# A change to a kernel

A Trainium2 kernel in raw Bass. Each change is traced through the code before it is run; then its result is given, and at the end why.

## The inputs

From the reference program:

~~~python
D_MODEL = 1024
BATCH = 1
SEQ = 512
DEPTH = 2
D_FF = 2816
EPS = 1e-6
FOURIER_GROUPS = 8
FOURIER_GROUP_DIM = 128
FOURIER_WIDTH = FOURIER_GROUPS * FOURIER_GROUP_DIM
DIL_PAIRS = ((128, 1), (512, 4), (2048, 16))
DIL_HEADS_PER_GROUP = 2
DIL_HEAD_DIM = 64
DIL_HEADS = DIL_HEADS_PER_GROUP * len(DIL_PAIRS)
DIL_WIDTH = DIL_HEADS * DIL_HEAD_DIM
DIL_OUT_WIDTH = DIL_HEADS_PER_GROUP * DIL_HEAD_DIM
DIFF_HEADS = 4
DIFF_HEAD_DIM = 64
DIFF_QK_WIDTH = DIFF_HEADS * 2 * DIFF_HEAD_DIM
DIFF_V_DIM = 2 * DIFF_HEAD_DIM
DIFF_V_WIDTH = DIFF_HEADS * DIFF_V_DIM
SUBLN_EPS = 1e-5
Q_BLOCK = 128
IN_WIDTH = FOURIER_WIDTH + 3 * DIL_WIDTH + 2 * DIFF_QK_WIDTH + DIFF_V_WIDTH
N_BRANCHES = 3
NUM_BUCKETS = 32
MAX_DISTANCE = 1024
N_BIAS_HEADS = DIL_HEADS + DIFF_HEADS
NEG_INF = -1e30
DEPTH_2 = 1
MEM_LEN = 256
ATTN_HEADS = 8
ATTN_KV_HEADS = 2
ATTN_HEAD_DIM = 64
ATTN_GROUP = ATTN_HEADS // ATTN_KV_HEADS
WINDOW = 128
ATTN_BLOCK = 128
ROPE_THETA = 10000.0
DN_HEADS = 4
def setup_inputs(seed=0):
    out = dict(first_inputs(seed))
    for name, value in second_inputs(seed + 1).items():
        if name != "x":
            out[name + "_2"] = value
    return out
def setup_inputs(seed=0):
    import zlib
    import numpy as np
    out = dict(_drawn_inputs(seed))
    spreads = {}
    factors = {'b_gate': 7.071,
     'g_dn_out_2': 4.432,
     'attn_sink_2': 8.0,
     'g_mix_post_2': 3.453,
     'g_cross_pre_2': 4.494,
     'g_mem_2': 2.917,
     'g_cross_post_2': 13.168,
     'g_ffn_pre_2': 11.047,
     'g_ffn_post_2': 22.847}
    for name, (base, spread) in spreads.items():
        noise = np.random.default_rng([zlib.crc32(name.encode()), seed]).standard_normal(out[name].shape)
        drawn = base * np.exp(spread * noise) if base else spread * noise
        out[name] = __import__('jax').numpy.asarray(drawn.astype(out[name].dtype))
    for name, factor in factors.items():
        out[name] = (out[name] * factor).astype(out[name].dtype)
    return out
~~~

## The kernel

This version passes the check below. Parts that the changes do not touch are left out, as marked.

~~~python
from contextlib import ExitStack, contextmanager
import numpy as np
import concourse.bass as bass
from concourse import mybir
F32 = mybir.dt.float32
F32R = mybir.dt.float32r
I32 = mybir.dt.int32
ALU = mybir.AluOpType
ACT = mybir.ActivationFunctionType
AX = mybir.AxisListType
ds = bass.ds
P = 128
S = 512
D = 1024
# ... lines 15 to 21 left out
def tile(t, k, n=S):
    if isinstance(k, int):
        return t[:, k, 0:n]
    return t[:, ds(k, 1), 0:n].rearrange("p o n -> p (o n)")
class Count:
# ... lines 27 to 31 left out
    def now(self, key):
        value = self.n.get(key, self.first.get(key, 0))
        for reg, per in self.loops:
            if per.get(key, 0):
                value = reg * per[key] + value
        return value
    def up(self, key, by=1):
        self.n[key] = self.n.get(key, self.first.get(key, 0)) + by
        return by
    def next(self, key, by=1):
        self.up(key, by)
        return self.now(key)
    def take(self, key):
        value = self.now(key)
        self.up(key)
        return value
# ... lines 48 to 72 left out
ACC_BEFORE = KT + 3 * KT * LAYERS
# ... lines 74 to 80 stand in the diff
VEC = {0: (0, 1024), 1: (1024, 384), 2: (1408, 256), 3: (1664, 256)}
VEC_COLS = 1920
HEAD_OF = [6, 7, 8, 9, 0, 1, 2, 3, 4, 5]
# ... lines 84 to 106 stand in the diff
    n = np.abs(rel)
    far = np.floor(8 + np.log(np.maximum(n, 1) / 8) / np.log(1024 / 8) * 8).astype(int)
    return np.where(rel > 0, 16, 0) + np.where(n < 8, n, np.minimum(far, 15))
def constants():
# ... lines 111 to 113 left out
    j = np.arange(EVEN)
    even = 2 * np.pi * (k[:, None] * 2 * j[None, :] % S) / S
    odd = 2 * np.pi * (k[:, None] * (2 * j[None, :P] + 1) % S) / S
# ... lines 117 to 127 stand in the diff
    i, j = k[:, None], k[None, :]
    incl = np.where(j >= i, 0, -1e30)
    level = [(i // (2 * b) == j // (2 * b)) & (i % (2 * b) >= b) & (j % (2 * b) < b) for b in (1, 2, 4, 8, 16, 32, 64)]
    corners = lambda m: np.concatenate([m[a:a + 64, a:a + 64] for a in (0, 64)])
# ... lines 132 to 137 left out
    rows = np.zeros((P, 8 * P))
# ... lines 139 to 142 left out
def column_major(v):
    return v.reshape(-1, P).T
def weight_jobs(w):
    k, m = w.shape
# ... lines 147 to 152 stand in the diff
        cols = slice(f0 * P, (f0 + n) * P)
        pair = np.stack([weight_jobs(gate[:, cols]), weight_jobs(up[:, cols])], 1)
        out += [pair.reshape(-1, P, D), weight_jobs(down[cols])]
        f0 += n
    return out
def build(nc, jobs, x_in, small_in, mem_in, pos_in, vec_in, lam_in, dft_in, eye_in,
          window_in, chunk_in, swap_in, rows8_in, out):
    NJ = jobs.shape[0]
    with ExitStack() as ctx:
        def sb(name, shape, dt=F32):
            return ctx.enter_context(nc.sbuf_tensor(name, shape, dt))
        def sem(name):
            return ctx.enter_context(nc.semaphore(name))
# ... lines 166 to 171 left out
        m_hi = sb("m_hi", [P, KT, S], F32R)
        m_lo = sb("m_lo", [P, KT, S], F32R)
        T = sb("T", [P, 8, S])
        gr, sg, ur, hf, xsq, acc, std = (T[:, i] for i in range(7))
        rs = sb("rs", [P, S])
        ones = sb("ones", [P, P])
        pt = sb("pt", [P, 30, S])
        tab = sb("tab", [P, BIAS_COLS])
        eye = sb("eye", [P, P])
# ... lines 181 to 188 left out
        ex = sb("ex", [P, 7, S])
        banks = ctx.enter_context(nc.psum_tensor("ps", [P, 8, S], F32))
        ps = [banks[:, i] for i in range(8)]
        x_in_part = [sem(f"x_in_part{i}") for i in range(4)]
        raw_full = [[sem(f"raw_full{i}_half{half}") for half in range(2)] for i in range(2)]
        hi_done = [sem(f"hi_done{i}") for i in range(2)]
        job_half = [sem(f"job_half{i}") for i in range(2)]
# ... lines 196 to 201 stand in the diff
            sc_full sc_free max_done exp_done prob_done tr_full tr_copied pv_full pv_copied ut_full
            ut_copied rows_full rows_copied mixw_exp mixw_done shares_stored shares_in oT_done total_done
            x_done tab2_in rope_full rope_done conv_done conv_silu rows_step gain_squared angles_ready
# ... lines 205 to 208 left out
        (loaded, mixer_in, tile_squared, par_ready, tab_full, silu_done, h_done,
# ... lines 210 to 217 left out
         query_norms, tokens_full, tokens_kept, lam_in_done, lam_full) = [sem(n) for n in names.split()]
        lane_names = """rows_in cross_full chunk_terms decay_done next_ready level_full turn_copied level_done
            gates_done values_ready keys_ready weights_ready query_out chunk_full y_copied outputs_done
            state_done rest_done"""
# ... lines 222 to 230 stand in the diff
        flat = pt[:, :, :].rearrange("p a n -> p (a n)")
        ident = eye[:, 0:P]
        QB, KB, VB, QC, KC, VC = 8, 11, 14, 17, 21, 25
        OC_OF = (18, 19, 20, 16)
        MIX = 12
# ... lines 236 to 246 stand in the diff
        rows_m = flat[0:2, KB * S:(KB + 3) * S].rearrange("p (g n) -> p g n", g=3)
# ... lines 248 to 265 left out
        cos, sin = tabt[:, 4], tabt[:, 5]
# ... lines 267 to 327 left out
        CORNERS = (slice(0, 64), slice(64, 128))
# ... lines 329 to 545 left out
        def _(pe):
# ... lines 547 to 555 left out
            def product(s, bank, hi, lo, ks, ready=None, n=S, stat=False):
                for k in ks:
# ... lines 558 to 567 left out
                    if stat == "tiles":
                        pe.wait_ge(tile_squared, c.next("tile_squared"))
                        mm = pe.matmul(ps[7][:, :], ones[:, :], T[:, k], start=k == 0, stop=k == KT - 1)
                        if k == KT - 1:
                            mm.then_inc(stat_done, c.up("stat"))
                return last
            def half_job(s, half, hi, lo, ready):
# ... lines 575 to 583 stand in the diff
                    last = pe.matmul(ps[s][:, :], w_hi[:, s, w], lo[:, k], start=False, stop=k == KT - 1)
# ... lines 585 to 588 left out
            def part_of_job(s, hi, lo, ks, ready=None, n=KT):
                if 0 in ks:
                    pe.wait_ge(evac[s], c.take(f"evac{s}"))
                for k in ks:
                    if k in (0, KT // 2):
                        pe.wait_ge(lo_done[s], c.next(f"lo{s}"))
                    if ready:
                        pe.wait_ge(ready[0], ready[1] + (k + 1))
# ... lines 597 to 668 left out
            def ffn(late=False, by_tokens=False):
                ready = (u_ready, c.now("u"))
                c.up("u", 16 if by_tokens else 8)
                for part, n in enumerate(FF_PARTS):
# ... lines 673 to 689 left out
                    with c.loop(pe, 2 if by_tokens and part == 2 else 3, PJOB):
                        job(0, m_hi, m_lo, range(n))
                        job(1, m_hi, m_lo, range(n))
                    if by_tokens and part == 2:
# ... lines 694 to 705 stand in the diff
                    else:
                        c.up("rows_copied")
                    for r in range(4):
                        mm = pe.transpose(ps[6 if i == 1 else 7][0:2, r * P:r * P + P], (nmax if i < 3 else total)[:, i % 3, r], ident)
                    mm.then_inc(rows_full, c.up("rows_full"))
# ... lines 711 to 723 stand in the diff
                    if g < 5:
# ... lines 725 to 727 left out
                    if 1 <= g <= 4:
                        pe.wait_ge(vt_done, c.take("vt_done"))
# ... lines 730 to 746 stand in the diff
                    src = flat[:, (VB * S - 64 + r * P):(VB * S + 64 + r * P)] if g == 0 else tokens(r, pt[:, VB + g])
# ... lines 748 to 750 left out
                mm.then_inc(vt_full, c.up("vt_full"))
# ... lines 752 to 764 left out
            def dilated(g):
                v_tiles(g)
                v = pt[:, VB + g].rearrange("p (t n) -> p t n", t=4)
                for h in range(2):
                    free = c.take("sc_free")
# ... lines 770 to 799 left out
            def dense():
                c.up("exp", 16)
                def scores(u):
                    h, r = 3 - u // 4, u % 4
                    free = c.take("sc_free")
# ... lines 805 to 812 left out
                def transposes(u):
                    pe.wait_ge(prob_done, c.next("prob"))
                    pe.wait_ge(tr_copied, c.take("tr_copied"))
                    for k in range(4):
                        mm = pe.transpose(ps[4][:, k * P:k * P + P], T[:, 7, k * P:k * P + P], ident)
                    mm.then_inc(tr_full, c.up("tr_full"))
                def values(u):
                    pe.wait_ge(tr_copied, c.now("tr_copied"))
                    pe.wait_ge(pv_copied, c.take("pv_copied"))
# ... lines 822 to 824 left out
                    mm.then_inc(pv_full, c.up("pv_full"))
                scores(0)
# ... lines 827 to 833 stand in the diff
                        scores(u + 2)
                        scores(u + 3)
                    half_job(u // 2 % 2, u % 2, m_hi, m_lo, ready=(m_ready, c.now("m")) if u < 2 else None)
                    if u == 0:
# ... lines 838 to 844 stand in the diff
                    pe.wait_ge(oT_done, c.next("oT_done"))
                    free = c.take("ut_copied")
                    if h >= 2:
                        pe.wait_ge(ut_copied, free - 1)
                        pe.wait_ge(m_ready, c.now("m") + h)
                    for r in range(4):
                        mm = pe.transpose(ps[7 - h % 2][:, r * P:r * P + P], pt[:, OC_OF[h], r * P:r * P + P], ident)
                    mm.then_inc(ut_full, c.up("ut_full"))
            def mixers():
                ready = (u_ready, c.now("u"))
# ... lines 855 to 866 left out
                with c.loop(pe, 4, PJOB):
                    for s in range(2):
                        pe.wait_ge(evac[s], c.take(f"evac{s}"))
                        ready = (m_ready, c.now("m")) if s == 0 else None
# ... lines 871 to 881 left out
            def second():
                ready = (u_ready, c.now("u"))
# ... lines 884 to 927 left out
                job(0, m_hi, m_lo, ready=(m_ready, m0), stat="tiles")
# ... lines 929 to 1009 left out
            def delta_net():
                free = c.now("ut_copied")
# ... lines 1012 to 1174 left out
            def new_part(d, s, m):
                nt, xc, level = four(LANE[d][0]), LANE[d][2][:, 0:256], lane_bank(d, "level")
                pe.wait_ge(level_done[d], inverse_count(s, m - 1))
                if m < 6:
                    for t in range(2):
                        for b in range(2):
                            for p in range(2):
                                h, rows = 2 * t + p, CORNERS[b]
# ... lines 1183 to 1219 left out
            def update(d, s, m):
# ... lines 1221 to 1223 left out
                if m < 6:
                    for t in range(2):
                        for p in range(2):
                            for b in range(2):
                                rows, at = CORNERS[p], (2 * b + t) * 64
# ... lines 1229 to 1250 left out
            def cross():
                ready = (u_ready, c.now("u"))
# ... lines 1253 to 1266 left out
                for h in range(4):
# ... lines 1268 to 1286 left out
                    for f in range(2):
                        for t in range(2):
                            mm = pe.matmul(ps[5 + f][:, :], vm(2 * h + f, t), T[:, 2 + t], start=t == 0, stop=t == 1)
                        if f or h == 3:
                            mm.then_inc(pv_full, c.up("pv_full"))
# ... lines 1292 to 1301 left out
            second()
# ... lines 1303 to 1312 stand in the diff
                    act.wait_ge(job_half[s], c.take(f"half{s}"))
                else:
                    act.wait_ge(raw_full[s][1], c.now(f"raw{s}"))
                    act.wait_ge(job_done[s], c.take(f"slot{s}"))
                act.activation(w_hi[:, s, half_of(half)], raw[:, s, half_of(half)], ACT.Copy).then_inc(hi_done[s], 1)
# ... lines 1318 to 1323 left out
            def prepare(k, gain, ready, n=S, weight=1.0):
                act.wait_ge(*ready)
# ... lines 1326 to 1339 left out
                act.activation(tile(m_hi, k), hf if src is None else src, ACT.Copy).then_inc(m_hi_done, c.up("m_hi"))
# ... lines 1341 to 1347 left out
            def ffn(before, finish, pumped=False, late=False):
                for part, n in enumerate(FF_PARTS):
                    ahead = int(part == 0 and late)
# ... lines 1351 to 1388 left out
            def residual_tiles(gain):
                residual_tile(0, 0, gain)
                with c.loop(act, 3, {**AJOB, "square": 2, "u_hi": 2}) as i:
                    pump(1)
                    residual_tile(1, i * 2 + 1, gain)
                    pump(0)
# ... lines 1395 to 1426 stand in the diff
                    pump(1)
                    act.wait_ge(max_done, c.next("max"))
                    e = T[:, 0:2].rearrange("p a n -> p (a n)")[:, 0:n]
                    act.activation(e, e, ACT.Exp).then_inc(exp_done, c.up("exp"))
# ... lines 1431 to 1435 left out
                    act.wait_ge(tr_full, c.next("tr_full"))
                    if g == 0:
                        act.activation(T[:, 3], ps[6][:, :], ACT.Copy)
                    act.activation(T[:, 2], ps[4][:, :], ACT.Copy).then_inc(tr_copied, c.up("tr_copied"))
# ... lines 1440 to 1445 left out
            def dilated_row(i):
                g, rows = i % 3, rows_m if i < 3 else rows_z
                act.wait_ge(rows_full, c.next("rows_full"))
                act.activation(natural(g, rows[:, g]), grouped(g, ps[6 if i == 1 else 7][0:2, :]), ACT.Copy).then_inc(rows_copied, c.up("rows_copied"))
            def mix_exp():
                act.wait_ge(max_done, c.next("max"))
                act.activation(rows_m, rows_m, ACT.Exp).then_inc(mixw_exp, c.up("mixw"))
            def dense():
                def exps(u):
                    act.wait_ge(max_done, c.next("max"))
                    b = u % 2
                    for m in range(2):
                        e = T[:, 2 * b + m]
                        ins = act.activation(e, e, ACT.Exp, scale=-1.0, bias=stats[:, 48 + 2 * b + m:49 + 2 * b + m],
# ... lines 1460 to 1469 stand in the diff
                    act.wait_ge(tr_full, c.next("tr_full"))
                    act.activation(T[:, 4 + u % 2], ps[4][:, :], ACT.Copy).then_inc(tr_copied, c.up("tr_copied"))
                    split(1 - u // 2 % 2, u % 2)
                    if u % 2:
# ... lines 1474 to 1479 stand in the diff
                    act.wait_ge(pv_full, c.next("pv_full"))
                    share = inverse_sums(u)[:, 0:1]
                    act.activation(pt[:, OC_OF[3 - u // 4], (u % 4) * P:(u % 4) * P + P], ps[5][:, 0:P], ACT.Copy, scale=share)
                    act.activation(T[:, 6, 0:P], ps[5][:, 0:P], ACT.Square, scale=share,
                                   accum_out=stats[:, 64 + u:65 + u]).then_inc(pv_copied, c.up("pv_copied"))
                    act.wait_ge(pv_copied, c.now("pv_copied"))
                    if u == 7:
                        act.wait_ge(mixw_done, c.next("mixd"))
                        act.dma_start(share_dram, rows_m.rearrange("p g n -> p (g n)")).then_inc(shares_stored, c.up("stored", 16))
                    if u == 9:
                        act.wait_ge(shares_stored, c.now("stored"))
                        for h in range(2):
                            act.dma_start(shares[64 * h:64 * h + 64].rearrange("p g n -> p (g n)"),
                                          bass.AP(share_dram.tensor, h * 3 * S, [[0, 64], [1, 3 * S]])).then_inc(shares_in, c.up("shares", 16))
# ... lines 1494 to 1499 left out
                    act.activation(tile(m_hi, 1 + h), ps[7 - h % 2][:, :], ACT.Copy, scale=subln).then_inc(m_hi_done, c.up("m_hi"))
                    act.sem_inc(ut_copied, c.up("ut_copied"))
# ... lines 1502 to 1513 left out
                                  bass.AP(vec_in.tensor, start, [[1, P], [1, BIAS_N[i]]])).then_inc(tab_full, c.up("tab", 16))
# ... lines 1515 to 1744 left out
                    act.activation(tile(m_hi, f), ps[7 - f % 2][:, :], ACT.Copy).then_inc(m_hi_done, c.up("m_hi"))
# ... lines 1746 to 1963 left out
        def _(dve):
            c = Count(FIRST, inner_loops)
            dve.memset(ones[:, :], 1.0)
# ... lines 1967 to 1973 stand in the diff
            dve.memset(eps[:, 0:1], EPS)
# ... lines 1975 to 1987 left out
                dve.tensor_tensor(acc[:, 0:n], acc[:, 0:n], xsq[:, 0:n], ALU.add).then_inc(acc_step, c.up("acc"))
# ... lines 1989 to 2022 left out
            def ffn(gain, late=False):
                reciprocal_rms()
                for part, n in enumerate(FF_PARTS):
# ... lines 2026 to 2033 left out
                                residual(s, i * 2 + s, 0.5)
# ... lines 2035 to 2046 stand in the diff
                    if g == 3:
# ... lines 2048 to 2050 left out
            def fold(a, half, out):
                dve.tensor_copy(half[:, 0:HALF:2 * P], a[:, 0:HALF:2 * P])
                dve.tensor_tensor(half[:, 1:2 * P], a[:, 1:2 * P], a[:, S - 1:2 * P:-1], ALU.add)
                step(dve.tensor_tensor(half[:, HALF:S], a[:, 1:2 * P], a[:, S - 1:2 * P:-1], ALU.subtract))
                dve.tensor_tensor(out[:, 0:P], half[:, 0:P], half[:, 2 * P:P:-1], ALU.add)
                dve.tensor_tensor(out[:, P:2 * P], half[:, 0:P], half[:, 2 * P:P:-1], ALU.subtract)
# ... lines 2057 to 2077 stand in the diff
                    dve.tensor_copy(pt[:, 29, 0:P], ps[6][:, 0:P])
                dve.tensor_copy(pt[:, VB + g], ps[5][:, :]).then_inc(vt_done, c.up("vt_done"))
# ... lines 2080 to 2082 left out
                for h in range(2):
                    dve.wait_ge(sc_full, c.next("sc_full"))
                    if h:
                        dve.wait_ge(tr_full, c.now("tr_full"))
# ... lines 2087 to 2103 left out
                    dve.tensor_reduce(total[:, g, :, h], l4, AX.X, ALU.add).then_inc(total_done, c.up("total"))
# ... lines 2105 to 2130 left out
                    dve.tensor_tensor(rows_m[:, 2], rows_m[:, 2], shared, ALU.mult).then_inc(mixw_done, c.up("mixw"))
# ... lines 2132 to 2140 left out
            def dense():
                def logits(u):
# ... lines 2143 to 2149 left out
                    dve.sem_inc(logits_ready, c.up("logits_ready"))
# ... lines 2151 to 2155 left out
                    dve.sem_inc(sc_free, c.up("sc_free"))
                def probabilities(u):
                    b = u % 2
                    dve.wait_ge(exp_done, c.next("exp"))
                    if u:
                        dve.wait_ge(prob_done, c.now("prob"))
                        dve.wait_ge(tr_full, c.next("tr_full"))
                    shares, ratio = inverse_sums(u), stats[:, 62:63]
                    step(dve.reciprocal(shares, stats[:, 52 + 2 * b:54 + 2 * b]))
                    step(dve.scalar_tensor_tensor(out=ratio, in0=stats[:, 52 + 2 * b:53 + 2 * b], scalar=par[:, 49:50], in1=shares[:, 1:2],
                                                  op0=ALU.mult, op1=ALU.mult))
# ... lines 2167 to 2177 stand in the diff
                    if u < 16:
# ... lines 2179 to 2201 left out
                    dve.tensor_tensor(o, o, stats[:, 92 - 4 * h:96 - 4 * h, None].broadcast_to([P, 4, P]), ALU.mult).then_inc(oT_done, c.up("oT_done"))
# ... lines 2203 to 2279 left out
                dve.tensor_tensor(acc[:, cs], acc[:, cs], xsq[:, cs], ALU.add).then_inc(acc_step, c.up("acc"))
# ... lines 2281 to 2300 left out
                dve.tensor_tensor(acc, acc, xsq, ALU.add).then_inc(acc_step, c.up("acc"))
# ... lines 2302 to 2348 left out
                        dve.tensor_copy(pt[:, AV], ps[6][:, :]).then_inc(vt_done, c.up("vt_done"))
# ... lines 2350 to 2435 left out
                dve.tensor_tensor(tile_of, tile_of, turned_part, ALU.add).then_inc(rope_done, c.up("rope_done"))
                dve.wait_ge(rope_done, c.now("rope_done"))
            def window_attention():
# ... lines 2439 to 2456 left out
                def shares(u):
# ... lines 2458 to 2470 left out
                z, e, ahead, back = T[0:8, 6], ktok[0:8, 0], ktok[0:8, 1], ktok[0:8, 2]
# ... lines 2472 to 2658 left out
                    dve.tensor_tensor(o, o, stats[:, 16 + 4 * r:20 + 4 * r, None].broadcast_to([P, 4, P]), ALU.mult).then_inc(oT_done, c.up("oT_done"))
# ... lines 2660 to 2752 left out
                    dve.sem_inc(pv_copied, c.up("pv_copied"))
# ... lines 2754 to 2760 left out
                        dve.sem_inc(sc_free, c.up("sc_free"))
                        step(dve.reciprocal(share, stats[:, 52:54]))
                        p = T[:, 0].rearrange("p (q n) -> p q n", q=2)
                        dve.tensor_tensor(p, p, share[:, :, None].broadcast_to([P, 2, 256]), ALU.mult).then_inc(prob_done, c.up("prob"))
# ... lines 2765 to 2781 left out
                dve.tensor_tensor(acc, acc, first_square[:, k], ALU.add).then_inc(acc_step, c.up("acc"))
# ... lines 2783 to 2804 left out
def bias_rows(rel_bias):
    rows = []
    for kind, (at, size) in VEC.items():
# ... lines 2808 to 2812 left out
def arrays_of(i):
    jobs = []
    for l in range(LAYERS):
        jobs += ffn_jobs(i["w_ffn1_gate"][l], i["w_ffn1_up"][l], i["w_ffn1_down"][l])
# ... lines 2817 to 2823 stand in the diff
        jobs += ffn_jobs(i["w_ffn2_gate"][l], i["w_ffn2_up"][l], i["w_ffn2_down"][l])
    w = i["w_in_2"][0]
    heads = w[:, :512].reshape(D, 2, 4, 64).transpose(0, 2, 1, 3).reshape(D, 512)
# ... lines 2827 to 2878 left out
~~~

## The check

Each version is built for the chip and then run in the instruction-level simulator with its race detector on. The run must end, and the outputs must be finite and agree with the reference within bounds. A version can fail by a data race, a semaphore race, a deadlock, NaN or inf, wrong values, a read of memory that it has not written, or a refusal by the build. The simulator fills memory that was never written with NaN and refuses most reads of bytes that still belong to an earlier tile.

## Change 1, to the kernel above

~~~diff
--- before.py
+++ after.py
@@ -74,7 +74,8 @@
 TWO_PI = (6.28125, 1.93500518798828125e-3, 3.0199159819567e-7)
 HALF = S // 2 + 1
 EVEN = P + 1
-DFT_COLS = 2 * P + 2 * HALF + 8 * EVEN
+FREQ = P // 2
+DFT_COLS = 2 * FREQ + 1 + 2 * HALF + EVEN
 BIAS_N = [896] * 4 + [256] * 2 + [128] * 4
 BIAS_AT = [sum(BIAS_N[:i]) for i in range(10)]
 BIAS_COLS = sum(BIAS_N)
@@ -84,23 +85,23 @@
 KIND_OF = [0, 0, 0, 0, 1, 1, 2, 2, 3, 3]
 PER = {
     "pe": {
-        "u": 24, "lo0": 214, "evac0": 107, "acc": 24, "stat": 3, "job0": 107, "lo1": 214, "evac1": 107, "job1": 107, "m": 65,
+        "u": 24, "lo0": 214, "evac0": 107, "acc": 24, "stat": 3, "job0": 107, "lo1": 214, "evac1": 107, "job1": 107, "m": 66,
         "vt_done": 7, "vt_full": 7, "sc_free": 22, "sc_full": 22, "exp": 22, "tr_copied": 22, "tr_full": 22, "pv_copied": 22,
-        "pv_full": 22, "ut_copied": 4, "ut_full": 4, "total": 6, "rows_copied": 6, "rows_full": 6, "tab": 176, "z_act": 8,
-        "z_full": 8, "y_done": 8, "pq": 8, "prob": 16, "oT_done": 4,
+        "pv_full": 22, "ut_copied": 4, "ut_full": 4, "total": 6, "rows_copied": 6, "rows_full": 6, "tab": 176, "z_act": 4,
+        "z_full": 4, "y_done": 5, "pq": 5, "placed": 64, "prob": 16, "oT_done": 4,
         "folded": 8, "middle": 1,
     },
     "act": {
         "square": 24, "u_hi": 24, "raw0": 1712, "slot0": 107, "half0": 107, "raw1": 1712, "slot1": 107, "half1": 107, "stat": 3, "std": 4, "evac0": 107,
-        "silu": 68, "job0": 107, "h": 53, "y_done": 8, "m_hi": 65, "job1": 107, "evac1": 107, "m": 65, "tab": 176, "max": 23, "exp": 22,
+        "silu": 68, "job0": 107, "h": 53, "y_done": 5, "m_hi": 66, "job1": 107, "evac1": 107, "m": 66, "tab": 176, "max": 23, "exp": 22,
         "tr_full": 22, "tr_copied": 22, "pv_full": 22, "pv_copied": 22, "ut_full": 4, "ut_copied": 4, "rows_full": 6,
-        "rows_copied": 6, "z_full": 8, "z_act": 8, "pq": 8, "q_copied": 8, "mixw": 1, "mixd": 1, "stored": 16, "shares": 32, "middle": 1,
+        "rows_copied": 6, "z_full": 4, "z_act": 4, "pq": 5, "q_copied": 4, "placed": 64, "mixw": 1, "mixd": 1, "stored": 16, "shares": 32,
     },
     "dve": {
         "dve": 93, "square": 24, "acc": 24, "u_hi": 24, "u": 24, "std": 4, "job0": 107, "evac0": 107, "job1": 107,
-        "evac1": 107, "silu": 68, "h": 53, "m_hi": 65, "m": 65, "tab": 176, "vt_full": 7, "vt_done": 7, "sc_full": 22,
-        "sc_free": 22, "max": 23, "exp": 22, "total": 6, "tr_full": 22, "q_copied": 8, "folded": 8, "pq": 8,
-        "y_done": 8, "rows": 6, "mixe": 1, "mixw": 1, "shares": 32, "prob": 16, "oT_done": 4, "pv_full": 22, "logits_ready": 16,
+        "evac1": 107, "silu": 68, "h": 53, "m_hi": 66, "m": 66, "tab": 176, "vt_full": 7, "vt_done": 7, "sc_full": 22,
+        "sc_free": 22, "max": 23, "exp": 22, "total": 6, "tr_full": 22, "q_copied": 4, "folded": 8, "pq": 5, "middle": 1,
+        "y_done": 5, "rows": 6, "mixe": 1, "mixw": 1, "shares": 32, "prob": 16, "oT_done": 4, "pv_full": 22, "logits_ready": 16,
     },
 }
 def bucket(rel):
@@ -117,11 +118,9 @@
     even_sin, odd_sin = np.sin(even), np.sin(odd)
     even_sin[:, [0, P]] = 0
     odd_sin[0] = 1 - 2 * (j[:P] % 2)
-    middle = np.zeros((P, 8, EVEN))
-    for g in range(8):
-        middle[g, g] = 1 - 2 * (j % 2)
-    c["dft"] = np.concatenate([np.cos(a) / 256, np.sin(a) / 256, np.cos(even), np.cos(odd), even_sin, odd_sin,
-                               middle.reshape(P, -1)], 1)
+    signs = np.broadcast_to(1 - 2 * (j % 2), (P, EVEN))
+    c["dft"] = np.concatenate([np.cos(a[:, :FREQ + 1]) / 256, np.sin(a[:, :FREQ]) / 256, np.cos(even), np.cos(odd),
+                               even_sin, odd_sin, signs], 1)
     c["eye"] = np.eye(P)
     w = np.arange(3 * P)
     c["window"] = np.where(abs(w[None, :] - P - k[:, None]) <= P, 0, -1e30)
@@ -147,6 +146,11 @@
     out = np.zeros((m // P, P, KT * P), np.float32)
     out[:, :, :k] = w.reshape(k // P, P, m // P, P).transpose(2, 1, 0, 3).reshape(m // P, P, k)
     return out
+def mirrored_rows(w):
+    groups = w.reshape(8, P, D)
+    back = np.zeros((8, FREQ, D), np.float32)
+    back[:, 0], back[:, 1:] = groups[:, FREQ], groups[:, :FREQ:-1]
+    return np.concatenate([groups[:, :FREQ].reshape(-1, D), back.reshape(-1, D)])
 def ffn_jobs(gate, up, down):
     out, f0 = [], 0
     for n in FF_PARTS:
@@ -196,6 +200,7 @@
         lo_done = [sem(f"lo_done{i}") for i in range(2)]
         job_done = [sem(f"job_done{i}") for i in range(2)]
         evac = [sem(f"evac{i}") for i in range(2)]
+        placed = sem("placed")
         names = """loaded mixer_in tile_squared par_ready tab_full silu_done h_done
             m_hi_done m_ready square_done acc_step u_hi_done u_ready stat_done std_done dve_step act_step
             out_done z_full z_act folded middle_full middle_copied pq_full q_copied y_done vt_full vt_done
@@ -222,9 +227,9 @@
         (rows_in, cross_full, chunk_terms, decay_done, next_ready, level_full, turn_copied, level_done, gates_done,
          values_ready, keys_ready, weights_ready, query_out, chunk_full, y_copied, outputs_done, state_done, rest_done) = [[sem(f"{n}{d}") for d in range(2)] for n in lane_names.split()]
         FIRST = {k + str(i): 1 for k in ("job", "slot", "half", "evac") for i in range(2)}
-        FIRST |= {k: 1 for k in ("q_copied", "vt_done", "sc_free", "tr_copied", "pv_copied",
+        FIRST |= {k: 1 for k in ("z_act", "vt_done", "sc_free", "tr_copied", "pv_copied",
                                  "ut_copied", "oT_done")}
-        FIRST |= {"lo0": 2, "lo1": 2, "rope_done": 2, "rows_copied": 2, "z_act": 2, "y_done": 2}
+        FIRST |= {"lo0": 2, "lo1": 2, "rope_done": 2, "rows_copied": 2}
         JOB = {f"{k}{s}": 1 for k in ("job", "evac") for s in range(2)}
         PJOB = {**JOB, "lo0": 2, "lo1": 2}
         AJOB = {**JOB, "raw0": 16, "raw1": 16, "slot0": 1, "slot1": 1, "half0": 1, "half1": 1}
@@ -236,11 +241,18 @@
         MIX_PART = 14
         YB, YC = 8, 16
         SCORES = (2, 6)
-        dft_c, dft_s = tab[:, 0:P], tab[:, P:2 * P]
-        cos_even, cos_odd = tab[:, 2 * P:2 * P + EVEN], tab[:, 2 * P + EVEN:2 * P + HALF]
-        sin_even, sin_odd = tab[:, 2 * P + HALF:2 * P + HALF + EVEN], tab[:, 2 * P + HALF + EVEN:2 * P + 2 * HALF]
-        middle_of = tab[0:8, 2 * P + 2 * HALF:DFT_COLS].rearrange("p (g n) -> p g n", g=8)
-        middle = T[0:8, 5, 0:P]
+        dft_c, dft_s = tab[:, 0:FREQ + 1], tab[:, FREQ + 1:P + 1]
+        cos_even, cos_odd = tab[:, P + 1:P + 1 + EVEN], tab[:, P + 1 + EVEN:P + 1 + HALF]
+        sin_even, sin_odd = tab[:, P + 1 + HALF:P + 1 + HALF + EVEN], tab[:, P + 1 + HALF + EVEN:P + 1 + 2 * HALF]
+        signs = tab[0:8, P + 1 + 2 * HALF:DFT_COLS]
+        z_cos, z_sin = T[:, 0, 0:2 * P], T[:, 1, 0:2 * P]
+        z_highest = T[:, 4, 0:16]
+        middle, middle_highest = T[0:8, 5], T[0:8, 4, 16:24]
+        sines = T[:, 6, 0:S - HALF]
+        mixed_rows = T[:, 2:4].rearrange("p a n -> p (a n)")
+        ahead, back = mixed_rows[:, 0:S], mixed_rows[:, S:0:-1]
+        highest = T[0:8, 7]
+        highest_hi, highest_lo = ex[0:8, 0].bitcast(F32R), ex[0:8, 1].bitcast(F32R)
         shares = pt[:, KB:KB + 3]
         nmax = stats[:, 0:24].rearrange("p (g t h) -> p g t h", g=3, t=4)
         total = stats[:, 24:48].rearrange("p (g t h) -> p g t h", g=3, t=4)
@@ -575,9 +587,11 @@
                 if half == 0:
                     pe.wait_ge(evac[s], c.take(f"evac{s}"))
                 pe.wait_ge(lo_done[s], c.next(f"lo{s}"))
+                if ready and half == 1:
+                    pe.wait_ge(placed, c.next("placed", 64))
                 for k in range(half * KT // 2, (half + 1) * KT // 2):
                     if ready:
-                        pe.wait_ge(ready[0], ready[1] + (k + 1))
+                        pe.wait_ge(ready[0], ready[1] + (2 * k + 1 if k < 4 else 2 * k - 6))
                     w = slice(k * P, k * P + P)
                     pe.matmul(ps[s][:, :], w_hi[:, s, w], hi[:, k], start=k == 0, stop=False)
                     pe.matmul(ps[s][:, :], w_lo[:, s, w], hi[:, k], start=False, stop=False)
@@ -694,12 +708,35 @@
                         last_pair(m_hi, m_lo)
                     c.up("m", n)
             def fourier():
-                def along_channels(g):
-                    pe.wait_ge(z_act, c.take("z_act") - 1)
-                    for part in range(4):
-                        mm = pe.matmul(ps[2 + g % 2][:, part * P:part * P + P], pt[:, g, part * P:part * P + P],
-                                       dft_c if part < 2 else dft_s, start=True, stop=True)
+                def along_channels(j):
+                    pe.wait_ge(z_act, c.take("z_act"))
+                    for part in range(2):
+                        for e in range(2):
+                            at = (2 * part + e) * (FREQ + 1)
+                            pe.matmul(ps[2][:, at:at + FREQ + 1], pt[:, 2 * j + e, part * P:part * P + P], dft_c, start=True, stop=True)
+                    for part in range(2):
+                        for e in range(2):
+                            at = (2 * part + e) * FREQ
+                            mm = pe.matmul(ps[3][:, at:at + FREQ], pt[:, 2 * j + e, (2 + part) * P:(3 + part) * P], dft_s, start=True, stop=True)
                     mm.then_inc(z_full, c.up("z_full"))
+                def along_tokens(j):
+                    p = ps[4 + j % 2]
+                    pe.wait_ge(z_act, c.now("z_act"))
+                    if j == 0:
+                        pe.wait_ge(middle_copied, c.next("middle"))
+                    elif j >= 2:
+                        pe.wait_ge(y_done, c.now("y_done") + (j - 1))
+                    pe.matmul(p[:, 0:EVEN], z_cos[:, 0:P], cos_even, start=True, stop=False)
+                    pe.matmul(p[:, 0:EVEN], middle[:, j * P:j * P + P], signs, start=False, stop=True)
+                    pe.matmul(p[:, EVEN:HALF], z_cos[:, P:2 * P], cos_odd, start=True, stop=True)
+                    pe.matmul(p[:, HALF:HALF + P - 1], z_sin[:, 0:P], sin_even[:, 1:P], start=True, stop=True)
+                    pe.matmul(p[:, HALF + P - 1:S], z_sin[:, P:2 * P], sin_odd, start=True, stop=True).then_inc(pq_full, c.up("pq"))
+                def highest_along_tokens():
+                    p = ps[4][0:8]
+                    pe.wait_ge(y_done, c.now("y_done") + 3)
+                    pe.matmul(p[:, 0:EVEN], z_highest[:, 0:8], cos_even, start=True, stop=False)
+                    pe.matmul(p[:, 0:EVEN], middle_highest, signs, start=False, stop=True)
+                    pe.matmul(p[:, EVEN:HALF], z_highest[:, 8:16], cos_odd, start=True, stop=True).then_inc(pq_full, c.up("pq"))
                 def dilated_row(i):
                     if i >= 2:
                         pe.wait_ge(rows_copied, c.take("rows_copied"))
@@ -711,13 +748,13 @@
                 pe.wait_ge(tab_full, c.next("tab", 128))
                 c.up("tab", 48)
                 pe.wait_ge(folded, c.next("folded", 8))
-                pe.matmul(ps[5][0:8, 0:P], pt[:, 0:8, 2 * P:2 * P + 1].rearrange("p g n -> p (g n)"), dft_c, start=True,
+                pe.matmul(ps[5][0:8, 0:FREQ + 1], pt[:, 0:8, 2 * P:2 * P + 1].rearrange("p g n -> p (g n)"), dft_c, start=True,
                           stop=True).then_inc(middle_full, 1)
                 pe.wait_ge(total_done, c.next("total", 6))
                 along_channels(0)
                 for g in range(8):
-                    if g < 7:
-                        along_channels(g + 1)
+                    if g in (1, 3, 5):
+                        along_channels(g // 2 + 1)
                     if g == 0:
                         pe.wait_ge(pv_copied, c.now("pv_copied"))
                         dilated_row(0)
@@ -730,17 +767,9 @@
                         for r in range(4):
                             mm = pe.transpose(ps[6][:, r * P:r * P + P], pt[:, VC + g - 1, r * P:r * P + P], ident)
                         mm.then_inc(vt_full, c.up("vt_full"))
-                    z = T[:, g % 2].rearrange("p (t n) -> p t n", t=4)
-                    pe.wait_ge(z_act, c.now("z_act") - (1 if g < 7 else 0))
-                    pe.wait_ge(y_done, c.take("y_done") - 1)
-                    p = ps[4 + g % 2]
-                    if g == 0:
-                        pe.wait_ge(middle_copied, c.next("middle"))
-                    pe.matmul(p[:, 0:EVEN], z[:, 0], cos_even, start=True, stop=False)
-                    pe.matmul(p[:, 0:EVEN], middle, middle_of[:, g], start=False, stop=True)
-                    pe.matmul(p[:, EVEN:HALF], z[:, 1], cos_odd, start=True, stop=True)
-                    pe.matmul(p[:, HALF:HALF + P - 1], z[:, 2], sin_even[:, 1:P], start=True, stop=True)
-                    pe.matmul(p[:, HALF + P - 1:S], z[:, 3], sin_odd, start=True, stop=True).then_inc(pq_full, c.up("pq"))
+                    if g % 2 == 0:
+                        along_tokens(g // 2)
+                highest_along_tokens()
             def v_tiles(g):
                 pe.wait_ge(vt_done, c.take("vt_done"))
                 for r in range(4):
@@ -827,7 +856,7 @@
                 pe.wait_ge(vt_done, c.now("vt_done"))
                 scores(1)
                 job(1, u_hi, u_lo)
-                pe.wait_ge(y_done, c.now("y_done"))
+                pe.wait_ge(y_done, c.next("y_done", 5))
                 for u in range(16):
                     transposes(u)
                     if u % 2 == 0 and 0 < u < 14:
@@ -838,7 +867,7 @@
                         scores(2)
                         scores(3)
                     values(u)
-                c.up("m", 8)
+                c.up("m", 9)
                 for h in range(4):
                     if h % 2 == 0:
                         job(h // 2, u_hi, u_lo)
@@ -1303,10 +1332,9 @@
         @block.scalar
         def _(act):
             c = Count(FIRST)
-            for free in (q_copied, tr_copied, pv_copied, ut_copied):
+            for free in (z_act, tr_copied, pv_copied, ut_copied):
                 act.sem_inc(free, 1)
-            for free in (rows_copied, z_act):
-                act.sem_inc(free, 2)
+            act.sem_inc(rows_copied, 2)
             def split(s, half):
                 if half == 0:
                     act.wait_ge(raw_full[s][0], c.next(f"raw{s}", 16))
@@ -1395,32 +1423,47 @@
                     residual_tile(0, i * 2 + 2, gain)
             def fourier():
                 act.wait_ge(tab_full, c.now("tab"))
-                act.wait_ge(middle_full, c.next("middle"))
-                act.activation(middle, ps[5][0:8, 0:P], ACT.Copy).then_inc(middle_copied, 1)
                 for g in range(8):
-                    act.wait_ge(z_full, c.next("z_full"))
-                    if g >= 2:
-                        act.wait_ge(pq_full, c.now("pq"))
-                    act.activation(T[:, g % 2], ps[2 + g % 2][:, :], ACT.Copy).then_inc(z_act, c.up("z_act"))
+                    if g == 0:
+                        along_channels(0)
                     if g == 1:
                         dilated_row(0)
                     if 1 <= g <= 5:
                         dilated_row(g)
                     if g == 5:
                         mix_exp()
-                    if g:
-                        sines_out(g - 1)
-                        fourier_out(g - 1)
+                    if g % 2:
+                        sines_out(g // 2)
+                        if g < 7:
+                            along_channels(g // 2 + 1)
                     pump(1 - g % 2)
                     if g:
                         gate(pt[:, g - 1], pt[:, g - 1], (g - 1) % 2, ACT.Sigmoid, bgate(0, g - 1))
-                sines_out(7)
-            def sines_out(g):
+                    if g % 2:
+                        fourier_out(g // 2)
+            def along_channels(j):
+                act.wait_ge(z_full, c.next("z_full"))
+                z = ps[2][:, 0:4 * (FREQ + 1)].rearrange("p (a n) -> p a n", n=FREQ + 1)
+                act.activation(z_cos.rearrange("p (a n) -> p a n", n=FREQ), z[:, :, 0:FREQ], ACT.Copy)
+                act.activation(z_highest.rearrange("p (a n) -> p a n", a=2)[:, :, 2 * j:2 * j + 2],
+                               z[:, :, FREQ].rearrange("p (a e) -> p a e", a=2), ACT.Copy)
+                act.activation(z_sin, ps[3][:, 0:2 * P], ACT.Copy).then_inc(z_act, c.up("z_act"))
+            def sines_out(j):
                 act.wait_ge(pq_full, c.next("pq"))
-                act.activation(T[:, 4 + 2 * (g % 2), 0:S - HALF], ps[4 + g % 2][:, HALF:S], ACT.Copy).then_inc(q_copied, c.up("q_copied"))
-            def fourier_out(g):
+                act.activation(sines, ps[4 + j % 2][:, HALF:S], ACT.Copy).then_inc(q_copied, c.up("q_copied"))
+            def fourier_out(j):
                 act.wait_ge(y_done, c.next("y_done"))
-                act.activation(tile(m_hi, g), T[:, 7 if g % 2 == 0 else 3], ACT.Copy).then_inc(m_hi_done, c.up("m_hi"))
+                act.activation(m_hi[:, j], ahead, ACT.Copy).then_inc(m_hi_done, c.up("m_hi"))
+                act.activation(m_hi[:, 4 + j], back, ACT.Copy).then_inc(m_hi_done, c.up("m_hi"))
+            def highest_out():
+                act.wait_ge(y_done, c.next("y_done"))
+                c.up("pq")
+                act.activation(highest_hi, highest, ACT.Copy).then_inc(m_hi_done, c.up("m_hi"))
+            def place_highest():
+                act.wait_ge(m_ready, c.now("m"))
+                for tiles, rows in ((m_hi, highest_hi), (m_lo, highest_lo)):
+                    for e in range(2):
+                        act.dma_start(tiles[64 * e:64 * e + 1, 4:8], rows[e:8:2]).then_inc(placed, c.up("placed", 16))
             def dilated(g):
                 n = 1024 if g == 0 else 512
                 for h in range(2):
@@ -1460,10 +1503,10 @@
                                              accum_out=stats[:, 52 + 2 * b + m:53 + 2 * b + m])
                     ins.then_inc(exp_done, c.up("exp"))
                 exps(0)
-                fourier_out(7)
+                highest_out()
                 exps(1)
                 load_biases(range(3))
-                c.up("m", 8)
+                c.up("m", 9)
                 last_gate = c.next("evac1")
                 c.up("job1")
                 for u in range(16):
@@ -1474,6 +1517,8 @@
                         skip(u // 2 % 2)
                     if u < 14:
                         exps(u + 2)
+                    if u == 0:
+                        place_highest()
                     if u == 14:
                         act.wait_ge(evac[1], last_gate)
                         act.activation(pt[:, 7], pt[:, 7], ACT.Sigmoid, bias=bgate(0, 7)).then_inc(silu_done, c.up("silu"))
@@ -1967,7 +2012,6 @@
             dve.memset(acc, 0.0).then_inc(dve_step, c.up("dve"))
             for s in range(2):
                 dve.sem_inc(evac[s], 1)
-            dve.sem_inc(y_done, 2)
             for free in (vt_done, sc_free, oT_done):
                 dve.sem_inc(free, 1)
             dve.sem_inc(rope_done, 2)
@@ -2035,12 +2079,18 @@
                     else:
                         residual_tiles(0.5, gain)
             def fourier():
+                dve.wait_ge(middle_full, c.next("middle"))
+                which = eye[0:8, 0:8]
+                dve.tensor_tensor(middle.rearrange("p (g n) -> p g n", g=8), ps[5][0:8, None, 0:FREQ].broadcast_to([8, 8, FREQ]),
+                                  which[:, :, None].broadcast_to([8, 8, FREQ]), ALU.mult)
+                dve.tensor_tensor(middle_highest, which, ps[5][0:8, FREQ:FREQ + 1].broadcast_to([8, 8]), ALU.mult).then_inc(middle_copied, 1)
                 for g in range(8):
                     if g:
                         scaled((g - 1) % 2, pt[:, g - 1])
-                        fourier_out(g - 1)
-                    if g > 1:
-                        fourier_low(g - 2)
+                    if g > 1 and g % 2 == 0:
+                        fourier_low(g // 2 - 1)
+                    if g % 2:
+                        fourier_out(g // 2)
                     if 1 <= g <= 4:
                         dve.wait_ge(vt_full, c.next("vt_full"))
                         dve.tensor_copy(pt[:, VC + g - 1], ps[6][:, :]).then_inc(vt_done, c.up("vt_done"))
@@ -2057,21 +2107,30 @@
                 dve.tensor_tensor(out[:, 2 * P + 1:3 * P], half[:, HALF:3 * P], half[:, S - 1:3 * P:-1], ALU.subtract)
                 dve.tensor_tensor(out[:, 3 * P + 1:S], half[:, HALF:3 * P], half[:, S - 1:3 * P:-1], ALU.add)
                 dve.tensor_copy(out[:, 2 * P:3 * P + 1:P], half[:, P:3 * P + 1:2 * P]).then_inc(folded, c.up("folded"))
-            def fourier_out(g):
+            def fourier_out(j):
                 dve.wait_ge(q_copied, c.next("q_copied"))
                 c.up("pq")
-                if g > 1:
-                    dve.wait_ge(m_ready, c.now("m"))
-                y, p, q = T[:, 7 if g % 2 == 0 else 3], ps[4 + g % 2], T[:, 4 + 2 * (g % 2)]
+                y, p, q = mixed_rows, ps[4 + j % 2], sines
                 dve.tensor_copy(y[:, 0:HALF:2 * P], p[:, 0:EVEN:P])
+                dve.tensor_copy(y[:, S:S + 1], p[:, 0:1])
                 dve.tensor_tensor(y[:, 2:HALF - 1:2], p[:, 1:P], q[:, 0:P - 1], ALU.subtract)
                 dve.tensor_tensor(y[:, S - 2:HALF - 1:-2], p[:, 1:P], q[:, 0:P - 1], ALU.add)
                 dve.tensor_tensor(y[:, 1:HALF - 1:2], p[:, EVEN:HALF], q[:, P - 1:S - HALF], ALU.subtract)
                 dve.tensor_tensor(y[:, S - 1:HALF - 1:-2], p[:, EVEN:HALF], q[:, P - 1:S - HALF], ALU.add).then_inc(y_done, c.up("y_done"))
-            def fourier_low(g):
+            def highest_out():
+                y, p = highest, ps[4][0:8]
+                dve.wait_ge(pq_full, c.next("pq"))
+                dve.tensor_copy(y[:, 0:HALF:2], p[:, 0:EVEN])
+                dve.tensor_copy(y[:, 1:HALF:2], p[:, EVEN:HALF])
+                dve.tensor_copy(y[:, S - 2:HALF - 1:-2], p[:, 1:P])
+                dve.tensor_copy(y[:, S - 1:HALF - 1:-2], p[:, EVEN:HALF]).then_inc(y_done, c.up("y_done"))
+            def fourier_low(j):
+                for k, y in ((j, ahead), (4 + j, back)):
+                    dve.wait_ge(m_hi_done, c.next("m_hi"))
+                    dve.tensor_tensor(m_lo[:, k], y, m_hi[:, k].bitcast(F32), ALU.subtract).then_inc(m_ready, c.up("m"))
+            def highest_low():
                 dve.wait_ge(m_hi_done, c.next("m_hi"))
-                dve.tensor_tensor(tile(m_lo, g), T[:, 7 if g % 2 == 0 else 3], tile(m_hi, g).bitcast(F32),
-                                  ALU.subtract).then_inc(m_ready, c.up("m"))
+                dve.tensor_tensor(highest_lo, highest, highest_hi.bitcast(F32), ALU.subtract).then_inc(m_ready, c.up("m"))
             def dilated(g):
                 dve.wait_ge(vt_full, c.next("vt_full"))
                 if g == 0:
@@ -2167,11 +2226,11 @@
                     dve.scalar_tensor_tensor(out=T[:, 7], in0=T[:, 2 * b + 1], scalar=ratio, in1=T[:, 2 * b],
                                              op0=ALU.mult, op1=ALU.add).then_inc(prob_done, c.up("prob"))
                 logits(0)
-                fourier_out(7)
-                fourier_low(6)
+                highest_out()
+                fourier_low(3)
+                highest_low()
+                dve.wait_ge(m_ready, c.now("m"))
                 probabilities(0)
-                fourier_low(7)
-                dve.wait_ge(m_ready, c.now("m"))
                 logits(1)
                 scaled(1, pt[:, 7])
                 for u in range(1, 17):
@@ -2817,7 +2876,7 @@
         gate = i["w_gate"][l]
         a = [weight_jobs(gate[:, D * j:D * j + D]) for j in range(3)]
         jobs += [weight_jobs(i["w_in"][l]), np.zeros((1, P, D), np.float32)]
-        jobs += [a[0], weight_jobs(i["w_br_a"][l])]
+        jobs += [a[0], weight_jobs(mirrored_rows(i["w_br_a"][l]))]
         gates = np.stack([a[1], a[2]], 1).reshape(-1, P, D)
         jobs += [gates[:2], weight_jobs(np.concatenate([i["w_br_b"][l], i["w_br_c"][l]])), gates[2:]]
         jobs.append(weight_jobs(i["w_out"][l]))
~~~

### Trace

1. Hunks in order.
 - Constants: FREQ = 64, so DFT_COLS = 129 + 514 + 129 = 772. PER changes m, m_hi, z_act, z_full, y_done, pq, q_copied, middle and placed.
 - The dft table is narrowed and `signs` replaces the per-group table. `mirrored_rows` reorders w_br_a.
 - New semaphore `placed`. FIRST drops y_done and q_copied, and sets z_act to 1.
 - New views: T0/T1 (z), T2:4 (mixed_rows), T4 (highest z), T5 (middle), T6 (sines), T7 and ex (highest).
 - PE: half_job waits, four channel pairs through ps[2]/ps[3], tokens through ps[4]/ps[5], a fifth product for the highest frequency.
 - ACT: pairwise copies, highest_out, and four DMAs in place_highest.
 - DVE: middle products, a pairwise fourier_out, highest_out, highest_low, and one m_ready wait removed.

2. Table offsets. dft_c is 0:65, dft_s 65:129, cos_even 129:258, cos_odd 258:386, sin_even 386:515, sin_odd 515:643, signs 643:772. The concatenation has widths 65, 64, 129, 128, 129, 128, 129. They match, and 772 fits in the tab's 4608 columns.

3. Channel products. ps[2] holds 4 × 65 = 260 columns and ps[3] 4 × 64 = 256, each within a 512-column bank. `z[:, :, 0:FREQ]` packs (part, e, n) into z_cos, so z_cos[:, 0:P] is the even fold of groups 2j and 2j+1. z_highest puts part 0 in 0:8 and part 1 in 8:16 at 2j+e. Sine at frequency 64 is zero, so omitting it is exact.

4. Is z_act counted correctly? It starts at 1. PE takes 1, 2, 3, 4 for channels 0..3. Tokens 0..3 wait 2, 3, 4, 5, each reached by the ACT copy of the same pair. The next layer begins at 5 by PER 4. ACT overwrites z_cos for j+1 only after sines_out(j) has waited pq j+1, so PE has finished reading it. That closes.

5. Middle. DVE waits middle_full 1 and writes middle[p, g, n] = ps5[p, n] times eye[p, g]. The multiply has one PSUM and one SBUF input, which the Trainium skill's PSUM page permits. PE waits middle_copied before its first use. middle_highest occupies T4 columns 16:24 and z_highest 0:16, so they are disjoint. Token pair 1 reuses ps[5] after that same middle_copied wait.

6. Banks ps[4]/ps[5]. Pair 2 waits y_done 1, pair 3 waits 2, and the highest product waits 3. Those are the DVE reads of pairs 0, 1 and 2. ACT's sine read of each bank precedes q_copied and thus y_done. In dense, `c.next("y_done", 5)` waits 5 before transposes(0) writes ps[4]. In layer 1 the base is 5, agreeing with PER.

7. Output values. fourier_out fills y[0] and y[256], even 2..254 and 510..258, odd 1..255 and 511..257, and y[512] = p[0]. back[t] = y[512-t], with back[0] = y[512]. For real input the real spectrum at channel 128-n is that at n with token frequency negated, so back serves channels 127..65. mirrored_rows places channel 128-n at position n and channel 64 at position 0. For `highest`, the slices have 129, 128, 127 and 128 elements on both sides.

8. Placement. highest row g = 2j+e. `rows[e:8:2]` gives j = 0..3 and lands at partition 64e of tiles 4..7, the zero position of each 64-row block. The source is [4, 512] and the destination [1, 4, 512]: 2048 elements each. The source steps partitions in dim 0 and the destination steps tiles within one partition, as the skill's DMA rules need. Whether dma_start accepts the unequal ranks is not printed, so this remains a modest build risk.

9. Order of placement. ACT waits m_ready at base + 9, after all m_hi/m_lo writes and highest_lo. The four DMAs add 64 to placed, and PE waits the full 64 before half 1 at u = 1, the first use of tiles 4..7. Intermediate counts are not used. half 0 uses tiles 0..3 with waits 1, 3, 5, 7; half 1 waits 2, 4, 6, 8. DVE increments as 0, 4, 1, 5, 2, 6, 3, 7, so every target names the right tile.

10. Can this circle deadlock? PE computes scores(0) and later waits y_done 5. DVE runs logits(0), then highest_out after pq 5, which PE has issued already. ACT exps(0) needs logits(0) only. At u = 0 PE issues scores(2) before reaching the placed wait at u = 1, so ACT's exps(2) before place_highest can finish. In the loop, ACT g = 1 needs pq 1 from PE g = 0, and its gate precedes its y_done wait. No cycle appears.

11. Reuse. sines is single-buffered: ACT waits y_done for j before sines_out(j+1). load_biases overwrites tab only after ACT passed y_done 5, hence after the last table read. T7 in probabilities(0) follows the m_ready wait, as does T2:4 in logits(1).

12. Removed wait. The old fourier_out held `dve.wait_ge(m_ready, c.now("m"))` before rewriting y. Now fourier_low(j-1) at g = 2j reads T2:4 and fourier_out(j) at g = 2j+1 rewrites it. ACT's reads are done, since fourier_low waited both m_hi_done increments. What remains is write after read on DVE alone. Its queue is strict FIFO by the skill, with a scaled instruction between the two; the skill's measured same-engine hazard is read after write, and it gives no case of a later write overtaking an earlier read. How the detector rates it is not printed, so doubt stays.

13. Counts. ACT and DVE m_hi and m rise from 8 to 9 per layer, 65 to 66. pq is five on each: ACT four waits plus c.up, DVE four c.up plus one wait. q_copied is four increments and four waits from zero. y_done is five everywhere. They agree.

14. Other users of ex, and of T2, are left out and are not guessed at.

15. Forecast: the printed arithmetic and waits hold. The riskiest new access is the DMA write of partitions 0 and 64 of tiles 4..7, closed by m_ready + 9 before it and placed 64 after it. The residual risks are the same-engine reuse of mixed_rows and the DMA shapes. A pass is the likelier result.

Verdict before the run: it passes the check (chance of passing: 70 in 100).

### Result

The version was refused by the build.

~~~text
ValueError: only gpsimd can initiate dmas that cast (dtypes that differ, or float32r to float32r), but attempted to cast in_=AP(tensor=SBTensorHandle(name='ex', shape=VecI64([128, 7, 512]), dtype=dt.float32r, base_partition=0, manual_sbuf_range=None, manual_base_name=None, donated_from=None), offset=0, ap=[[7168, 4], [1, 512]], const_val=None, runtime_checks=(), dep_tracking_offset=None) to out=AP(tensor=SBTensorHandle(name='m_hi', shape=VecI64([128, 8, 512]), dtype=dt.float32r, base_partition=0, manual_sbuf_range=None, manual_base_name=None, donated_from=None), offset=2048, ap=[[4096, 1], [512, 4], [1, 512]], const_val=None, runtime_checks=(), dep_tracking_offset=None)
  line 2003, in _: mixers(lambda: last_tile(LAYER_COLS["g_mix"]), LAYER_COLS["g_ffn2"])
  line 1576, in mixers: dense()
  line 1521, in dense: place_highest()
  line 1466, in place_highest: act.dma_start(tiles[64 * e:64 * e + 1, 4:8], rows[e:8:2]).then_inc(placed, c.up("placed", 16))
~~~

## Trying a fix

The build refuses the first DMA of `place_highest` because it is issued from ACT and counts as a cast. `ex` is the source and `m_hi` the destination, both float32r in the message: `highest_hi` is `ex[0:8, 0].bitcast(F32R)`, and `m_hi` is allocated as F32R. The Trainium skill's DMA page states that a float32r source is read as float32, so a float32r destination always casts, and casts belong to GpSimd. The change's new line `act.dma_start(tiles[64 * e:64 * e + 1, 4:8], rows[e:8:2])` sets this off; the `m_lo` pass of its loop has the same fault. ACT and DVE have already written rounded values, so only a copy of bits is needed. Viewing both ends as F32 supplies it and keeps the queue, order and counts.

~~~diff
--- before.py
+++ after.py
@@ -1464,5 +1464,5 @@
                 for tiles, rows in ((m_hi, highest_hi), (m_lo, highest_lo)):
                     for e in range(2):
-                        act.dma_start(tiles[64 * e:64 * e + 1, 4:8], rows[e:8:2]).then_inc(placed, c.up("placed", 16))
+                        act.dma_start(tiles[64 * e:64 * e + 1, 4:8].bitcast(F32), rows[e:8:2].bitcast(F32)).then_inc(placed, c.up("placed", 16))
             def dilated(g):
                 n = 1024 if g == 0 else 512
~~~

Both ends are float32 in all four DMAs, so none casts, and the rounded bits arrive unchanged. The semaphore counts stay as they were. The refusal may have hidden others: the shapes [1, 4, 512] and [4, 512] differ in rank, and the build may object to float32r matmul operands written through an F32 view. The unguarded reuse of `mixed_rows` on DVE also remains untested by the detector. A pass is somewhat likelier than not. Chance of passing: 60 in 100.

The patched version failed with a data race.

~~~text
RaceCondition: Single-core race (core 0)
WRITE(T) without proper synchronization with prior op READ(T) which is DVE instruction #304, but this WRITE is only synchronized with DVE instructions through #303.
Prior Instruction I-12850 : DVE TensorTensor wait:S[m_hi_done]>=R[DVE_tmp_12847] out=[dt.float32r@m_lo_set:[[4096, 128], [1, 512]]] in=[dt.float32@T_set+1024:[[4096, 128], [1, 512]], dt.float32@m_hi_set:[[4096, 128], [1, 512]]] op=AluOpType.subtract  update:S[m_ready]++1
Current Instruction I-12864 : DVE TensorCopy wait:S[q_copied]>=R[DVE_tmp_12505] out=[dt.float32@T_set+1024:[[4096, 128], [256, 2]]] in=[dt.float32@ps_set+2560:[[4096, 128], [128, 2]]] 
~~~

### A second try, on top of the first

The refusal of the DMAs is gone, so the first cause was right; a second fault that it hid now shows. Step 12 named this reuse but leaned on queue order, which the detector does not accept. Instruction #304, the prior `TensorTensor`, is the first subtraction of `fourier_low(0)`: it reads `ahead` at `T_set+1024`, which is `T[:, 2]`. The current `TensorCopy` reads `ps_set+2560`, bank 5, so it is the first write of `fourier_out(1)` into `mixed_rows`. Its `q_copied` wait orders it only through DVE #303. The change deleted `dve.wait_ge(m_ready, c.now("m"))` from `fourier_out`. Pairs 1, 2 and 3 each get it back before their first write; there `c.now("m")` already counts both subtractions, so the read of `back` is covered as well.

~~~diff
--- before.py
+++ after.py
@@ -2111,4 +2111,6 @@
                 dve.wait_ge(q_copied, c.next("q_copied"))
                 c.up("pq")
+                if j:
+                    dve.wait_ge(m_ready, c.now("m"))
                 y, p, q = mixed_rows, ps[4 + j % 2], sines
                 dve.tensor_copy(y[:, 0:HALF:2 * P], p[:, 0:EVEN:P])
~~~

For j of 1 to 3 the wait asks for base + 2j, which DVE's own `fourier_low` calls raise before it, so it cannot deadlock and changes no count. It orders every later write of `mixed_rows` after both reads. `highest_low` already has its `m_ready` wait. The detector stopped at layer-early work, so later code is untested: the placement DMAs, left-out users of `T[:, 2]` and `ex`, and the values. A pass is likelier than not. Chance of passing: 72 in 100.

The patched version passed the check.

The pass confirms both patches together; the patched version was not run on a chip. The restored wait orders each rewrite of `mixed_rows` after both reads in the preceding `fourier_low`, which is the order that the detector found missing. No run printed here shows whether a chip would let the later write overtake the read. One line of the forecast is false: "`highest_low` already has its `m_ready` wait". `highest_low` waits on `m_hi_done`; the `m_ready` wait follows it in `dense`.

## Why change 1 failed

The first message itself states the rule that only gpsimd may start a casting DMA; equal float32r dtypes do not help. Before the change ACT and DVE filled these tiles without such a DMA.

The race rests on another rule: the detector accepts this DVE write over the earlier DVE read only when a wait or an explicit drain orders them. The old `fourier_out` had that wait from g = 2 on, with two alternating buffers.

On a chip. The build refuses this version, so no program exists and nothing reaches a chip.

The trace in hindsight. Step 8 missed the cause by an omission. It checked element counts, partitions and ranks of the transfer, then wrote "Whether dma_start accepts the unequal ranks is not printed, so this remains a modest build risk." It never checked dtype against the issuing engine, though the printed lines give all three facts: the allocation of `m_hi`, the bitcast of `ex`, and `act.dma_start`. The rank worry was empty: the patched version keeps the same shapes and passed.

Step 15 repeated the omission by calling the transfer "closed by m_ready + 9 before it and placed 64 after it"; semaphores cannot make an operand legal. Its claim that "the printed arithmetic and waits hold" fails for the waits.

Step 12 found the removed `m_ready` wait and left it at "doubt stays". The second run settles that: the detector reports the gap as a data race once the DMAs build. The recounted targets of step 9 hold: 1, 3, 5, 7 and 2, 4, 6, 8.

To carry over. When a change adds a DMA on the scalar or sync queue, check the dtype of both operands as the call passes them: a float32r destination counts as a cast even from a float32r source, and only gpsimd may issue it. When it removes a wait before a compute instruction rewrites a buffer, find another wait or an explicit drain that orders the write after the last read, even on one engine.
